# A change to a kernel

A Trainium2 kernel in raw Bass. Each change is traced through the code before it is run; then its result is given, and at the end why.

## The inputs

From the reference program:

~~~python
D_MODEL = 1024
BATCH = 1
SEQ = 512
DEPTH = 2
CTX_LEN = 256
GRID_W = 64
HEAD_DIM = 64
N_HEADS_A = (D_MODEL // 2) // HEAD_DIM
N_KV_A = N_HEADS_A // 4
GQA_GROUP = N_HEADS_A // N_KV_A
WINDOW = 128
BLOCK = 128
BAND = BLOCK + 2 * WINDOW
CONV_CH = D_MODEL // 4
CONV_W = 3
DIFF_DIM = 32
N_HEADS_C = (D_MODEL // 4) // (2 * DIFF_DIM)
N_EXPERTS = 16
EXPERT_FF = D_MODEL
CAPACITY_FACTOR = 2
ROPE_THETA = 10000.0
EPS = 1e-6
NEG_INF = -1e30
A_Q = N_HEADS_A * HEAD_DIM
A_KV = N_KV_A * HEAD_DIM
C_QK = N_HEADS_C * 2 * DIFF_DIM
C_V = N_HEADS_C * 2 * DIFF_DIM
PROJ_SPLITS = (A_Q, A_KV, A_KV, CONV_CH, CONV_CH, CONV_CH, C_QK, C_QK, C_V)
PROJ_DIM = A_Q + 2 * A_KV + 3 * CONV_CH + 2 * C_QK + C_V
MIX_DIM = A_Q + CONV_CH + C_V
kernel_name = 'hybrid_parallel_heads_ec_moe_dit'
_drawn_inputs = setup_inputs
def setup_inputs(seed: int = 0) -> dict:
    key = jax.random.key(seed)
    ks = jax.random.split(key, 20)
    D = D_MODEL
    f32 = jnp.float32
    def nrm(k, shape, s):
        return jax.random.normal(k, shape, f32) * s
    return {
        'x': nrm(ks[0], (BATCH, SEQ, D), 1.0),
        'c': nrm(ks[1], (BATCH, D), 1.0),
        'ctx': nrm(ks[2], (BATCH, CTX_LEN, D), 1.0),
        'c_ctx': nrm(ks[3], (D,), 1.0),
        'w_ada': nrm(ks[4], (DEPTH, D, 6 * D), 0.5 * D ** -0.5),
        'b_ada': nrm(ks[5], (DEPTH, 6 * D), 0.02),
        'norm1': 1.0 + nrm(ks[6], (DEPTH, D), 0.02),
        'norm2': 1.0 + nrm(ks[7], (DEPTH, D), 0.02),
        'w_in': nrm(ks[8], (DEPTH, D, PROJ_DIM), D ** -0.5),
        'w_out': nrm(ks[9], (DEPTH, MIX_DIM, D), MIX_DIM ** -0.5),
        'attn_sink': nrm(ks[10], (DEPTH, N_HEADS_A), 0.5),
        'conv_w': nrm(ks[11], (DEPTH, CONV_W, CONV_CH), CONV_W ** -0.5),
        'diff_lambda': nrm(ks[12], (DEPTH, 4, DIFF_DIM), 0.1),
        'diff_subln': 1.0 + nrm(ks[13], (DEPTH, 2 * DIFF_DIM), 0.02),
        'router': nrm(ks[14], (DEPTH, D, N_EXPERTS), D ** -0.5),
        'w_gate': nrm(ks[15], (DEPTH, N_EXPERTS, D, EXPERT_FF), D ** -0.5),
        'w_up': nrm(ks[16], (DEPTH, N_EXPERTS, D, EXPERT_FF), D ** -0.5),
        'w_down': nrm(ks[17], (DEPTH, N_EXPERTS, EXPERT_FF, D), EXPERT_FF ** -0.5),
        'norm_final': 1.0 + nrm(ks[18], (D,), 0.02),
    }
def setup_inputs(seed=0):
    import zlib
    import numpy as np
    out = dict(_drawn_inputs(seed))
    spreads = {}
    factors = {'norm1': 5.367,
     'norm2': 6.235,
     'attn_sink': 8.0,
     'diff_subln': 190.915,
     'norm_final': 23.819,
     'diff_lambda': 2.739}
    for name, (base, spread) in spreads.items():
        noise = np.random.default_rng([zlib.crc32(name.encode()), seed]).standard_normal(out[name].shape)
        drawn = base * np.exp(spread * noise) if base else spread * noise
        out[name] = __import__('jax').numpy.asarray(drawn.astype(out[name].dtype))
    for name, factor in factors.items():
        out[name] = (out[name] * factor).astype(out[name].dtype)
    return out
~~~

## The kernel

This version passes the check below. Parts that the changes do not touch are left out, as marked.

~~~python
import math
from contextlib import ExitStack
import numpy as np
import concourse.bass as bass
from concourse import mybir
F32 = mybir.dt.float32
F32R = mybir.dt.float32r
BF16 = mybir.dt.bfloat16
U32 = mybir.dt.uint32
ALU = mybir.AluOpType
ACT = mybir.ActivationFunctionType
AX_X = mybir.AxisListType.X
AX_XY = mybir.AxisListType.XY
P = 128
# ... lines 15 to 18 left out
RING = 12
# ... lines 20 to 26 left out
def rope_tables(seq):
# ... lines 28 to 39 left out
    tab = np.concatenate(parts, 1)
# ... lines 41 to 52 left out
def build_program(nc, x, ctx, w_ada, w_adat, w_ahead, c_rows, w_in, w_out, router, w_gate, w_up, w_down, norm_final, small_in, rope, numbers, out):
    DEPTH, D = w_adat.shape[0], x.shape[2]
    PROJ = 256 * w_in.shape[1]
    GROUPS = 12
    HEAD_GROUPS = w_ada.shape[1]
    SEQ, CTX = x.shape[1], ctx.shape[1]
    NX, NC = SEQ // P, CTX // P
    NB = NX + NC
    T = NB * P
    KD = D // P
    NE = router.shape[3]
# ... lines 64 to 78 left out
    def sem(name):
        return es.enter_context(nc.semaphore(name))
# ... lines 81 to 86 left out
    BIG = 7680
# ... lines 88 to 108 left out
    WK = BIG + 14592
    ropet = area(WK, NX, 192)
# ... lines 111 to 117 left out
    n_x = [area(BIG + at, D) for at in (7424, 8448, 10240)]
    n_n = [area(BIG + 11264 + D * n, D) for n in range(2)]
    n_j = area(BIG + 5376, D)
    AHEAD = 2
    ahead = area(BIG + 9472, AHEAD * P)
    ahead_no = area(BIG + 9728, AHEAD * P)
# ... lines 124 to 161 left out
    bcol = small[:, 62:158].rearrange("p (l k) -> p l k", l=DEPTH)
# ... lines 163 to 166 left out
    cs = sb("cs", [P, KD, 32])
# ... lines 168 to 183 left out
    rout = sb("rout", [P, DEPTH, KD, 2 * NE])
# ... lines 185 to 209 left out
    where = {}
    def plan(key, srcs):
        where[key] = len(units)
# ... lines 213 to 220 left out
    LONG_UNITS, LONG_SLOTS = w_adat.shape[1], 5
    AHEAD_UNITS = w_ahead.shape[1]
    assert 4 * HEAD_GROUPS == 2 * AHEAD_UNITS == 4 * NX
    LONG_CHUNK = 4 * HEAD_GROUPS
    LONG_CHUNKS = 2 * LONG_UNITS
# ... lines 226 to 228 left out
    for l in range(DEPTH):
# ... lines 230 to 235 left out
        turn = RING + len(EXTRA[l])
        plan(("exp", l), [None for m in range(UNITS_E * NE) if m % turn < RING])
# ... lines 238 to 250 stand in the diff
    TURN = [RING + len(x) for x in EXTRA]
    FIRST_IN_RING = 8
    def place_in_turn(l, u):
        if l == 0 or not FIRST_IN_RING <= u < RING + EARLY[l]:
# ... lines 255 to 284 left out
        before = sum(len(range(u % LONG_SLOTS, LONG_UNITS, LONG_SLOTS)) for j in range(l))
# ... lines 286 to 290 left out
    for l in range(DEPTH):
        assert sum(LONG_A[l]) + sum(LONG_D[l]) == LONG_CHUNKS * long_streams(l)
    def arrive(e, n):
# ... lines 294 to 301 stand in the diff
    s_col = sem("ada_col")
    s_lamx = sem("lambda_sums")
    dch = sem("dve_chain")
    ach = sem("act_chain")
    pch = sem("pool_chain")
# ... lines 307 to 319 stand in the diff
    s_end = sem("out_stored")
    chains = {"d": 0, "a": 0, "p": 0}
    def dlink(e, ins):
        chains["d"] += 1
        ins.then_inc(dch, 1)
        e.wait_ge(dch, chains["d"])
# ... lines 326 to 412 left out
    def signals(l):
# ... lines 414 to 422 left out
        s |= dict(dsq=2, dnorm=SQUARE_CHUNKS, dss=SQUARE_CHUNKS, drt=SQUARE_CHUNKS)
        s |= dict(cm=6 if l < DEPTH - 1 else 3, cx=3, ce=conv_results(l, 99))
        s |= dict.fromkeys("li".split(), 1)
        s |= dict.fromkeys("asub aexp aff aT pad rows ri".split(), len(list_groups(l)))
        s |= dict(gl=16, xtl=3, xsl=3) if l < DEPTH - 1 else dict(gl=0, xtl=0, xsl=0)
# ... lines 428 to 437 stand in the diff
        s |= {f"stn{j}": 16 * len(range(j, n, 2)) for j in range(2)}
        return s
# ... lines 440 to 448 left out
    LS = [Layer(l) for l in range(DEPTH)]
    def mixc(k):
        return convo[:, k - 4, :] if k in (4, 5) else hT[:, k, :]
    def toks(b):
        return slice(b * P, (b + 1) * P)
# ... lines 454 to 464 left out
        return h_n[t % 2] if l == DEPTH - 1 else o_n[t % 2]
# ... lines 466 to 474 stand in the diff
        return LS[l]("pb", t + 1) if t < NB - 1 else (free, spent(where[("winD", l)]) + 3)
    def conv_done(l, j, part):
        if part == "main":
            if l < DEPTH - 1:
                return LS[l]("cm", j + 1)
# ... lines 480 to 506 left out
    def _(sp):
        def load(n):
            if n >= RING:
                sp.wait_ge(free, spent(n) - RING + 1)
            src, k = units[n]
            sp.dma_start(slot(n, k), src).then_inc(landed[n % RING], 16)
        def load_long_ada(l, u):
# ... lines 514 to 524 stand in the diff
                    for j in range(AHEAD, 3):
                        sp.dma_start(n_x[j], res[toks(j), :]).then_inc(lead_in[j], 16)
                    for j in range(AHEAD, 3):
                        sp.wait_ge(*rows_landed(l, j))
                if n == where[("winD", l)]:
                    sp.wait_ge(free, spent(where[("winC", l, 0)] + LONG_SLOTS) - RING + 1)
                    if l == 0:
                        sp.dma_start(long_slot(l, LONG_SLOTS),
                                     c_rows.rearrange("(a s) k -> a s k", a=1).broadcast_to([P, 2, D])).then_inc(s_crow, 16)
                    else:
                        sp.wait_ge(s_crd, 16)
                        sp.dma_start(c_row(l, 0), silu_row[0:1, :].broadcast_to([P, D])).then_inc(s_crow, 16)
                    for u in range(2):
                        load_long_ada(l, u)
                if n == where[("winC", l, 0)]:
                    for u in range(2, LONG_UNITS):
                        load_long_ada(l, u)
                    sp.wait_ge(*long_summed(l, LONG_UNITS))
                    if l == 0:
                        sp.wait_ge(s_crd, 16)
                if l == DEPTH - 1 and n == where[("wout", l)] + 3:
                    sp.wait_ge(*LS[l]("S", 8 * nq(l)))
# ... lines 547 to 549 left out
            sp.wait_ge(*LS[l]("AV", 6 * nq(l)))
            sp.wait_ge(*LS[l]("dnorm", SQUARE_CHUNKS))
            def load_long(which, expert, m0):
                for q in range(4):
                    m = m0 + q
                    dst, sem_of, _ = long_place(l, m)
                    if m < TURN[l] and place_in_turn(l, m) < RING:
                        sp.wait_ge(free, spent(base) + place_in_turn(l, m) + 1 - RING)
                    elif m >= TURN[l]:
                        sp.wait_ge(free, spent(base) + m + 1 - TURN[l])
                    if m == RING + EARLY[l]:
                        sp.wait_ge(free, spent(where[("wout", l)]) + 4)
                        if l < DEPTH - 1:
                            sp.wait_ge(*LS[l]("gl", 16))
                            sp.wait_ge(*LS[l]("ot", nq(l)))
                            for j in range(3):
                                sp.wait_ge(*LS[l](f"stx{j}", 16 * len(range(j, nq(l), 3))))
                            for j in range(2):
                                sp.wait_ge(*LS[l](f"stn{j}", 16 * len(range(j, nq(l), 2))))
                    if l == DEPTH - 1 and m == TURN[l] - 1:
                        for j in range(2):
                            sp.wait_ge(*LS[l](f"stn{j}", 16 * len(range(j, nq(l), 2))))
                    sp.dma_start(dst.rearrange("p (k n) -> p k n", k=2), wv[which][expert, q]).then_inc(sem_of, 16)
# ... lines 573 to 579 left out
        sp.wait_ge(free, spent(where[("exp", DEPTH - 1)]) + FGAIN_UNIT + 1)
        sp.wait_ge(*long_place(DEPTH - 1, UNITS_E * NE - 1)[1:])
        sp.dma_start(fgain, norm_final.rearrange("(a n) -> a n", a=1).broadcast_to([P, D])).then_inc(s_nf, 16)
        for t in range(NX):
            sp.wait_ge(f_out, t + 1)
            sp.dma_start(out[0, toks(t), :], held[t]).then_inc(s_end, 16)
        sp.wait_ge(s_end, 16 * NX)
    @block.gpsimd
    def _(pool):
# ... lines 589 to 612 left out
        pool.affine_select(out=sel[:], in_=sel[:], compare_op=ALU.not_equal, fill=1.0, base=-96,
                           pattern=[[-1, NE]], channel_multiplier=1).then_inc(s_const, 1)
        for l in range(DEPTH):
            L = LS[l]
            def rows(b):
                if l == 0:
                    return x[0, toks(b), :] if b < NX else ctx[0, (b - NX) * P:(b - NX + 1) * P, :]
                return res[toks(b), :]
            if l:
                pool.wait_ge(*LS[l - 1]("sc", 16 * NE))
                pool.wait_ge(*LS[l - 1]("sk", 16 * NE))
# ... lines 624 to 632 stand in the diff
                pool.dma_start(silu_row.rearrange("(a s) k -> a s k", a=1), long_slot(0, LONG_SLOTS)[0:1]).then_inc(s_crd, 16)
            def load_ahead(u):
# ... lines 635 to 667 left out
            for t in range(nq(l)):
                if t == NX + 1:
                    latents_gathered()
                if l < DEPTH - 1:
                    pool.wait_ge(*L("x1", t + 1))
                    pool.dma_start(res[toks(t), :], o_x[t % 3]).then_inc(L[f"stx{t % 3}"], 16)
                pool.wait_ge(*L("oxn", t + 1))
                pool.dma_start(xnd[toks(t), :], row_n(l, t)).then_inc(L[f"stn{t % 2}"], 16)
# ... lines 676 to 686 left out
            if l == DEPTH - 1:
# ... lines 688 to 690 left out
                pool.dma_start(modrow[:], numbers.broadcast_to([P, SEQ])).then_inc(s_num, 16)
# ... lines 692 to 695 left out
            def gather():
                pool.indirect_dma_start(out=xg[l][0:n_tok, :], out_offset=None, in_=xnd,
                                        in_offset=bass.IndirectOffsetOnAxis(ap=gidx[0:n_tok, 0:1], axis=0)
                                        ).then_inc(L["gat"], 16)
            if l < DEPTH - 1:
# ... lines 701 to 703 left out
                pool.indirect_dma_start(out=xg[l][CAPX:CAP, :], out_offset=None, in_=xnd,
                                        in_offset=bass.IndirectOffsetOnAxis(ap=cidx[:, 0:1], axis=0)
                                        ).then_inc(L["gat"], 16)
# ... lines 707 to 709 left out
            pool.wait_ge(*L("gat", 16))
# ... lines 711 to 713 left out
            if l == DEPTH - 1:
                with pool.Fori(0, NE - 2) as e:
                    pool.wait_ge(*L("gat", e * 16 + 32))
                    pool.wait_ge(*L("xt", e + 2))
                    pool.tensor_copy(gidx[0:n_tok, :], iT[0:n_tok, bass.ds(e + 2, 1)]).then_inc(L["gi"], 1)
                    pool.wait_ge(*L("gi", e + 1))
# ... lines 720 to 725 left out
            def add_latent():
                pool.indirect_dma_start(out=halves_of,
                                        out_offset=bass.IndirectOffsetOnAxis(ap=sidx[:, 0:1], axis=0),
                                        in_=yg[l][:, 0:512], in_offset=None, compute_op=ALU.add
                                        ).then_inc(L["sc"], 16)
            def add_context():
                pool.indirect_dma_start(out=quarters_of,
                                        out_offset=bass.IndirectOffsetOnAxis(ap=sidx[:, 1:2], axis=0),
# ... lines 734 to 740 stand in the diff
                pool.wait_ge(*L("xt", e + 2))
                pool.tensor_copy(gidx[0:n_tok, :], iT[0:n_tok, bass.ds(e + 2, 1)]).then_inc(L["gi"], 1)
                pool.wait_ge(*L("gi", e * gi_e + 1))
# ... lines 744 to 746 left out
                pool.tensor_copy(sidx[:, 0:1], jT[:, 0, bass.ds(e, 1)]).then_inc(L["gi"], 1)
                if both:
                    pool.tensor_copy(sidx[:, 1:2], jT[:, 1, bass.ds(e, 1)]).then_inc(L["gi"], 1)
                pool.wait_ge(*L("gi", e * gi_e + gi_e))
# ... lines 751 to 758 left out
            for e in (NE - 2, NE - 1):
                plink(pool, pool.tensor_copy(sidx[:], jT[:, :, e]))
                if e == NE - 1:
                    for j in range(AHEAD):
                        pool.dma_start(n_x[j], res[toks(j), :]).then_inc(lead_in[j], 16)
                    for j in range(AHEAD):
                        pool.wait_ge(lead_in[j], 16)
# ... lines 766 to 770 left out
                pool.wait_ge(*L("sc", e * 16 + 16))
                idle(2).then_inc(L["yf"], 1)
    @block.scalar
# ... lines 774 to 780 stand in the diff
        act.wait_ge(s_lamx, 1)
        act.activation(lam2[:], lam2[:], ACT.Exp).then_inc(s_lam, 1)
        act.wait_ge(s_const, 1)
        for l in range(DEPTH):
            L = LS[l]
            def squared(t):
                act.wait_ge(*rows_landed(l, t))
                if l and t < AHEAD:
                    act.wait_ge(ahead_x, t + 1)
                alink(act, act.activation(n_j, n_x[t % 3], ACT.Square, accum_out=stat[:, 0, t:t + 1]))
# ... lines 791 to 797 stand in the diff
                    act.wait_ge(s_norm[0], l + 1)
                    act.wait_ge(*L("nt", t + 1))
                    for k in range(4, 8):
# ... lines 801 to 806 stand in the diff
                if i + 2 < NB:
                    squared(i + 2)
                if 1 <= i <= NB:
# ... lines 810 to 814 left out
                    if t < NX:
                        if t >= 1:
                            act.wait_ge(*L("rope", t))
# ... lines 818 to 831 left out
            for i in range(NB + 1):
# ... lines 833 to 842 left out
                if i >= 1 and i - 1 < nq(l):
                    t = i - 1
                    act.wait_ge(*L("tb", t + 1))
                    for r in range(0, P, HEAD):
                        for x in range(2):
# ... lines 848 to 853 stand in the diff
            def exponent(st, x):
                u = 2 * st.i + x
# ... lines 856 to 887 left out
            act.wait_ge(s_norm[1], l + 1)
            def second_gates_kept():
                n = 512 if l == DEPTH - 1 else 768
                act.wait_ge(*L("gx", 2 if l == DEPTH - 1 else 3))
                act.activation(g2row[l][:, 0:n], psum[:, 0:n], ACT.Copy).then_inc(L["g2e"], 1)
# ... lines 893 to 931 left out
            if l < DEPTH - 1:
                act.wait_ge(ahead_sum, 4 * AHEAD_UNITS)
# ... lines 934 to 947 left out
    def _(pe):
        mm, tr = pe.matmul, pe.transpose
        pe.wait_ge(s_const, 1)
        pe.wait_ge(s_cs, 1)
        def ada_mm(gi, at=0):
            l, g = ada_order[gi]
            if gi:
                pe.wait_ge(s_row, gi)
# ... lines 956 to 962 left out
        def ada_tr(gi, b=1):
            pe.wait_ge(s_row, gi + 1)
            if gi:
                pe.wait_ge(s_col, gi)
# ... lines 967 to 969 left out
        def turn_block(l, t):
            pe.wait_ge(*LS[l]("xn", t + 1))
            for k in range(KD):
                ins = tr(bank(k // 4, P, (k % 4) * P), n_n[t % 2][:, k * P:(k + 1) * P], ident[:])
            ins.then_inc(LS[l]["nt"], 1)
        for gi in range(4):
# ... lines 976 to 979 left out
        for l in range(DEPTH):
            L = LS[l]
            last = l == DEPTH - 1
            for i in range(NB + 2):
                if i < NB:
                    t = i
# ... lines 986 to 992 stand in the diff
                    t = i - 1
                    pe.wait_ge(*L("hd", t + 1))
                    pe.wait_ge(*L("ha", t + 1))
                    if t >= 2:
                        pe.wait_ge(*L("kvc", t - 1))
                        pe.wait_ge(*L("rope", min(t - 1, NX)))
                    for j in range(3):
# ... lines 1000 to 1004 left out
                        for k in range(KD):
                            ins = mm(dst, hT[:, k, toks(t)], slot(where[("winA", l)] + j, 8)[:, k, :], start=k == 0,
                                     stop=k == KD - 1)
                        if t == (NX if last and j < 2 else NB) - 1:
# ... lines 1009 to 1015 stand in the diff
                    if t < NX:
                        pe.wait_ge(*L("rope", t + 1))
# ... lines 1018 to 1031 left out
            for i in range(NB + 1):
                if i < NB:
                    t = i
                    if t < 2:
                        pe.wait_ge(*L("kvc", NB - 1 + t))
# ... lines 1037 to 1052 left out
                if i >= 1:
# ... lines 1054 to 1058 left out
                    if t == 0:
                        pe.wait_ge(*L("ke", NB))
# ... lines 1061 to 1136 left out
            def values(st):
# ... lines 1138 to 1158 left out
                        ins = mm(psum[64 * x:64 * x + 64, a0:a0 + P], v, PT[bufs[x]][:, n, :], start=n == 0,
                                 stop=n == len(st.blocks) - 1)
# ... lines 1161 to 1167 stand in the diff
                if ks[-1] == KD - 1:
                    ins.then_inc(L["gx"], 1)
            pe.wait_ge(*L("kde", NB))
# ... lines 1171 to 1196 left out
            def second_gates():
# ... lines 1198 to 1202 left out
                if not last:
                    for k in range(KD):
                        r0, c0 = 32 * (k // 2), 512 + (k % 2) * P
                        ins = mm(psum[r0:r0 + CAPC, c0:c0 + P], mod[:, l, 40 + k, 1:2].broadcast_to([P, CAPC]),
                                 ident[:], start=True, stop=True)
# ... lines 1208 to 1214 stand in the diff
                        arrive(pe, wo + k // 2)
                    if k == 6 and t in (0, nq(l) // 2):
                        pe.wait_ge(*L("dnorm", 2 if t == 0 else SQUARE_CHUNKS))
                    for n in range(2):
                        ins = mm(bank(2 * (t % 2) + n), mixc(k)[:, toks(t)], slot(wo + k // 2, 2)[:, k % 2, n * 512:(n + 1) * 512],
# ... lines 1220 to 1222 left out
                if t < nq(l) - 1 and ks[-1] == KD - 1:
                    ins.then_inc(L["po"], 1)
            def turned_rows(t):
                pe.wait_ge(*L("x1", t + 1))
                if t == 0:
                    pe.wait_ge(*L("gxe", 1 if last else 2))
# ... lines 1229 to 1234 left out
            def logit_parts(t):
                if t == 0:
                    pe.wait_ge(*L("gxe", 1 if last else 2))
# ... lines 1238 to 1265 left out
            for i in range(nq(l) + 1):
                if i < nq(l):
                    if i == 1:
                        pe.wait_ge(*L("gxe", 1))
# ... lines 1270 to 1289 left out
                if i == NX + 2:
                    pe.wait_ge(*L("g2e", 1))
# ... lines 1292 to 1304 left out
            pe.wait_ge(*L("g2e", 1))
            def turn_rows(e):
                pe.wait_ge(*L("gat", e * 16 + 16))
# ... lines 1308 to 1367 left out
            def turn_context():
                pe.wait_ge(*L("gat", 16))
# ... lines 1370 to 1467 left out
    def _(dve):
        tt, ts, stt = dve.tensor_tensor, dve.tensor_scalar, dve.scalar_tensor_tensor
# ... lines 1470 to 1489 left out
        dve.wait_ge(s_lamr, 16)
        lv = lamr.rearrange("p (a two d) -> p a two d", two=2, d=DIFF)
        dlink(dve, tt(lamp[:].rearrange("p l j d -> p (l j) d"), lv[:, :, 0, :], lv[:, :, 1, :], ALU.mult))
        dve.tensor_reduce(lam2[:].rearrange("p l j -> p (l j)"), lamp[:].rearrange("p l j d -> p (l j) d"),
                          axis=AX_X, op=ALU.add).then_inc(s_lamx, 1)
# ... lines 1495 to 1497 left out
        def ada_row(gi, b=0):
            l, g = ada_order[gi]
            if gi:
                dve.wait_ge(s_adaT, gi)
            dve.wait_ge(free, where[("ada", l, g)] + 2)
            dve.tensor_copy(modrow[:], bank(b)).then_inc(s_row, 1)
        def ada_col(gi, b=1):
            l, g = ada_order[gi]
            dve.wait_ge(s_adaT, gi + 1)
            parts = bank(b).rearrange("p (c j m) -> p c m j", c=4, j=4)
            dlink(dve, dve.tensor_reduce(modsum[:], parts[:, :, 0:2, :], axis=AX_X, op=ALU.add))
            tt(mod[:, l, 4 * g:4 * g + 4, :], modsum[:],
               bcol[:, l, 4 * g:4 * g + 4].unsqueeze(2).broadcast_to([P, 4, 2]), ALU.add).then_inc(s_col, 1)
            if g == 3:
                dve.wait_ge(s_col, gi + 1)
                norm_scales(l, 0, 2)
        def norm_scales(l, which, n):
            c0, n0 = (8, 32)[which], 16 + 16 * which + 8 * l
            stt(acol[:, l, which, :, 0:n], mod[:, l, c0:c0 + 8, 0:n], 1.0,
                pack[:, n0:n0 + 8].unsqueeze(2).broadcast_to([P, 8, n]), ALU.add, ALU.mult).then_inc(s_norm[which], 1)
        def long_sums(l, first, count):
            n = long_streams(l)
            for o in range(first, first + count):
# ... lines 1521 to 1529 left out
                stt(products[:, o % 3, :], long_slot(l, u % LONG_SLOTS)[:, j, :], 1.0, c_row(l, s), ALU.mult, ALU.mult,
                    accum_out=mod[:, l, LONG_CHUNK + c, s:s + 1]).then_inc(long_sum, 1)
# ... lines 1532 to 1539 stand in the diff
                dve.wait_ge(s_ahead_c, 16)
            dve.wait_ge(ahead_landed[u % AHEAD_SLOTS], 16 * (u // AHEAD_SLOTS + 1))
            for o in range(4 * u, 4 * u + 4):
# ... lines 1543 to 1545 left out
                stt(ahead_p[u == AHEAD_UNITS - 1][:, o % 2, :], ahead_w[u % AHEAD_SLOTS][:, c % 2, :], 1.0, ahead_c[:, s, :], ALU.mult, ALU.mult,
                    accum_out=mod[:, 1, c, s:s + 1]).then_inc(ahead_sum, 1)
# ... lines 1548 to 1556 stand in the diff
            dve.wait_ge(*L("rt", t + 1))
            dlink(dve, dve.reciprocal(stat[:, 2, t:t + 1], stat[:, 1, t:t + 1]))
            if t >= 2:
                dve.wait_ge(*L("nt", t - 1))
            ts(n_n[t % 2], n_x[t % 3], stat[:, 2, t:t + 1], None, ALU.mult).then_inc(L["xn"], 1)
# ... lines 1562 to 1569 stand in the diff
            S = tab[:, dim:2 * dim]
            s4 = src.rearrange("p (g ax half i) -> p g ax half i", ax=2, half=2, i=h)
# ... lines 1572 to 1577 left out
        for l in range(DEPTH):
# ... lines 1579 to 1582 left out
            for i in range(NB + 2):
                if i < NB:
                    t, s = i, stream(i)
                    dve.wait_ge(*L("nt", t + 1))
                    for k in range(4):
# ... lines 1588 to 1601 stand in the diff
                    C = swap_sin(bank(2 + t % 2), HW, HEAD, tab, rtmp)
                    dlink(dve, tt(rq[t % 2].rearrange("p (h d) -> p h d", d=HEAD),
                                  bank(2 + t % 2).rearrange("p (h d) -> p h d", d=HEAD),
                                  C.unsqueeze(1).broadcast_to([P, HW, HEAD]), ALU.mult))
                    dlink(dve, tt(rq[t % 2], rq[t % 2], rtmp, ALU.add))
# ... lines 1607 to 1612 left out
                    tt(rk[t % 2].rearrange("p (g two d) -> p g two d", g=NKV, two=2),
                       k_out.unsqueeze(2).broadcast_to(twice),
                       rtmp[:, 0:P].rearrange("p (g d) -> p g d", d=HEAD).unsqueeze(2).broadcast_to(twice), ALU.add
                       ).then_inc(L["rope"], 1)
# ... lines 1617 to 1621 left out
            for i in range(NB + 1):
                long_sums(l, sum(LONG_A[l]) + sum(LONG_D[l][:i]), LONG_D[l][i])
                if i < NX:
                    t = i
                    dve.wait_ge(*done_b(l, t))
                    if t < 2:
                        dve.wait_ge(*L("ta", NB))
                    else:
                        dve.wait_ge(*L("tb", t - 1))
                    dve.wait_ge(*(L("ropeb", t) if t else L("rope", NX)))
# ... lines 1632 to 1635 left out
                    tt(rq[t % 2], rq[t % 2], rtmp, ALU.add).then_inc(L["ropeb"], 1)
# ... lines 1637 to 1651 left out
                dve.tensor_reduce(smx[:, 0, u % 8:u % 8 + 1], scored(st, x), axis=AX_X if st.kind == "W" else AX_XY, op=ALU.max,
                                  negate=True).then_inc(L["nm"], 1)
# ... lines 1654 to 1660 stand in the diff
                    dlink(dve, tt(shift_prod, plain, mod[:, l, 24:32, s:s + 1].broadcast_to([P, KD, NE]), ALU.mult))
                    dlink(dve, dve.tensor_reduce(shift_part[:, NE * s:NE * s + NE], shift_prod.rearrange("p k e -> p e k"),
                                                 axis=AX_X, op=ALU.add))
                if not last:
                    dve.tensor_reduce(sel_ctx, ident[:].rearrange("p (j e) -> p e j", j=4)[:, NE:2 * NE, :], axis=AX_X, op=ALU.add)
# ... lines 1666 to 1700 left out
            for i in range(len(steps) + 4):
# ... lines 1702 to 1722 left out
                if 1 <= i <= len(steps) and steps[i - 1].kind == "D":
# ... lines 1724 to 1728 left out
                    stt(p0, p1, smx[:, 2, u + 1:u + 2], p0, ALU.mult, ALU.add).then_inc(L["scaled"], 1)
# ... lines 1730 to 1735 left out
            dve.wait_ge(*L("gx", 1 if last else 2))
            dve.tensor_copy(g1row[0], bank(gates_at(0), D)).then_inc(L["gxe"], 1)
# ... lines 1738 to 1743 left out
            if not last:
                dve.wait_ge(*L("dnorm", SQUARE_CHUNKS))
                dve.tensor_copy(g1row[1], bank(gates_at(1), D)).then_inc(L["gxe"], 1)
# ... lines 1747 to 1811 left out
            def context_placed():
                dve.wait_ge(*L("rows", 2))
                ts(cidx[:], ctx_i[0:CAPC, 0:1], float(SEQ), None, ALU.add)
                ts(iT[CAPX:CAP, :], ctx_i[CAPX:CAP, :], float(SEQ), None, ALU.add).then_inc(L["ri"], 1)
# ... lines 1816 to 1819 left out
            dve.wait_ge(*L("gxe", 1 if last else 2))
            dve.wait_ge(*L("dnorm", SQUARE_CHUNKS))
            for t in range(nq(l)):
# ... lines 1823 to 1834 left out
                tt(row_x(l, t), row_x(l, t), part, ALU.add).then_inc(L["x1"], 1)
# ... lines 1836 to 1886 left out
            def rows_out(e, units_done):
# ... lines 1888 to 1894 left out
                dve.tensor_copy(gcur[:, 0:n_set], gT[:, 0:n_set, e] if isinstance(e, int)
                                else gT[:, 0:n_set, bass.ds(e, 1)]).then_inc(L["gc"], 1)
# ... lines 1897 to 1903 stand in the diff
                    dve.wait_ge(*L("g2e", 1))
                if last:
# ... lines 1906 to 1918 left out
            def first_latents():
# ... lines 1920 to 1922 left out
                tt(c0, c0, mod[:, l, 24:32, 0:1].broadcast_to([P, 8, CAPX]), ALU.add).then_inc(L["xsl"], 1)
            def first_context():
# ... lines 1925 to 1929 left out
                tt(c1, c1, mod[:, l, 24:32, 1:2].broadcast_to([P, 8, CAPC]), ALU.add).then_inc(L["xs"], 1)
# ... lines 1931 to 1973 left out
            dve.wait_ge(*L("yg", e))
# ... lines 1975 to 1981 stand in the diff
            dve.wait_ge(*L("gc", e + 1))
            dve.wait_ge(last_lat, 1)
            stt(yg[l][:, 0:512], bank(6), gcur[:, 0:1], g2row[l][:, 0:512], ALU.mult, ALU.mult).then_inc(lat_yg, 1)
            for t in range(AHEAD):
                dve.wait_ge(ahead_mm, t + 1)
                dve.wait_ge(*rows_landed(l + 1, t))
                tt(n_x[t], n_x[t], bank(2 + 2 * t, D), ALU.add).then_inc(ahead_x, 1)
# ... lines 1989 to 1991 left out
        def final_sum(t):
            dve.wait_ge(*LS[-1]("sa", 2 * (NE - 2) + 1 + t + 1))
# ... lines 1994 to 1998 left out
            tt(rows_h, rows_h, halves, ALU.add).then_inc(f_sum, 1)
        dve.wait_ge(s_nf, 16)
        dve.wait_ge(*LS[-1]("ad", 2 * (NE - 2)))
# ... lines 2002 to 2042 left out
~~~

## The check

Each version is built for the chip and then run in the instruction-level simulator with its race detector on. The run must end, and the outputs must be finite and agree with the reference within bounds. A version can fail by a data race, a semaphore race, a deadlock, NaN or inf, wrong values, a read of memory that it has not written, or a refusal by the build. The simulator fills memory that was never written with NaN and refuses most reads of bytes that still belong to an earlier tile.

## Change 1, to the kernel above

~~~diff
--- before.py
+++ after.py
@@ -238,13 +238,11 @@
     ahead_sum = sem("ahead_sum")
     ahead_landed = [sem(f"ahead_landed{s}") for s in range(AHEAD_SLOTS)]
     s_ahead_c = sem("ahead_c_rows")
-    s_ahead_mod = sem("ahead_mod_complete")
     long_sum = sem("long_sum")
     long_landed = [sem(f"long_landed{s}") for s in range(LONG_SLOTS)]
     s_crow = sem("c_rows_loaded")
     s_crs = sem("c_rows_silu")
     s_crd = sem("silu_row_stored")
-    s_mod = sem("mod_complete")
     free = sem("ring_free")
     landed = [sem(f"ring_landed{s}") for s in range(RING)]
     extra_landed = [sem(f"extra_landed{s}") for s in range(EARLY[1] + len(LATE))]
@@ -294,8 +292,7 @@
         e.wait_ge(landed[n % RING], 16 * (n // RING + 1))
     s_const = sem("const_made")
     s_cload = sem("const_loaded")
-    s_rout = sem("router_loaded")
-    s_lamr = sem("lambdas_loaded")
+    s_lamr = sem("lambdas_then_router_loaded")
     s_cs = sem("silu_ready")
     s_row = sem("ada_row")
     s_adaT = sem("ada_transposed")
@@ -307,13 +304,14 @@
     s_norm = [sem("norm_scales1"), sem("norm_scales2")]
     s_lam = sem("lambda_ready")
     s_nf = sem("final_gain_loaded")
-    s_num = sem("numbers_loaded")
+    s_num = sem("first_then_all_numbers_loaded")
     f_sum = sem("final_summed")
-    s_ahead_no = sem("ahead_numbers_loaded")
     last_lat = sem("last_latents_down")
     lat_yg = sem("last_latents_gated")
     ahead_mm = sem("ahead_rows_summed")
     ahead_x = sem("ahead_rows_complete")
+    first_in = [sem(f"first_in{j}") for j in range(3)]
+    first_tab = sem("first_rope_table")
     lead_in = [sem(f"lead_in{j}") for j in range(3)]
     f_rms = sem("final_rms")
     f_out = sem("final_scaled")
@@ -428,10 +426,10 @@
         s |= dict.fromkeys("xt xm xs gc silu he th hs yg".split(), NE)
         gates = 3 if l < DEPTH - 1 else 2
         both = l < DEPTH - 1
-        s |= dict(tab=16, gx=gates, gxe=gates - 1, g2e=1, po=n - 1, gat=16 * NE, gc=NE)
+        s |= dict(tab=16 * (l > 0), gx=gates, gxe=gates - 1, g2e=1, po=n - 1, gat=16 * NE, gc=NE)
         s |= dict(sc=16 * NE, sk=16 * NE, yf=NE + 1, gi=3 * (NE - 2), sa=0, ad=0) if both else dict(
             sc=0, sk=0, yf=0, gi=NE - 2, sa=2 * NE + 1, ad=2 * NE)
-        s |= {f"nx{j}": 16 * len(range(j + 3 * (l > 0), NB, 3)) for j in range(3)}
+        s |= {f"nx{j}": 16 * len(range(j + 3, NB, 3)) for j in range(3)}
         s |= {f"{name}{j}": 16 * len(range(j, n, 3)) for j in range(3) for name in ("ox", "stx")}
         if l == DEPTH - 1:
             s |= {f"stx{j}": 0 for j in range(3)}
@@ -466,9 +464,11 @@
     def sums_at(blk, h):
         return 1 + 4 * (blk % 2) + 2 * h
     def rows_landed(l, t):
-        if l and t < 3:
-            return lead_in[t], 16 * l
-        return LS[l](f"nx{t % 3}", 16 * (t // 3 + (l == 0)))
+        if t < 3:
+            return (lead_in if l else first_in)[t], 16
+        return LS[l](f"nx{t % 3}", 16 * (t // 3))
+    def table_landed(l):
+        return LS[l]("tab", 16) if l else (first_tab, 16)
     def done_a(l, t):
         return LS[l]("pa", t + 1) if t < NB - 1 else (free, spent(where[("winA", l)]) + 3)
     def done_b(l, t):
@@ -514,11 +514,21 @@
             if u >= LONG_SLOTS:
                 sp.wait_ge(*long_summed(l, u - LONG_SLOTS + 1))
             sp.dma_start(long_slot(l, u % LONG_SLOTS), w_adat[l, u]).then_inc(long_landed[u % LONG_SLOTS], 16)
+        def first_rows(t):
+            sp.dma_start(n_x[t], x[0, toks(t), :]).then_inc(first_in[t], 16)
         n = 0
         sp.dma_start(small[:], small_in[:, 0:SMALL]).then_inc(s_cload, 16)
         for l in range(DEPTH):
             base = where[("exp", l)]
             while n < base:
+                if n == 2:
+                    first_rows(0)
+                if l == 0 and n == where[("winA", 0)]:
+                    first_rows(1)
+                if l == 0 and n == where[("winA", 0)] + 2:
+                    first_rows(2)
+                if l == 0 and n == where[("winA", 0)] + 3:
+                    sp.dma_start(ropet, rope).then_inc(first_tab, 16)
                 if l and n == where[("winA", l)] + 3:
                     sp.wait_ge(*LS[l - 1]("sc", 16 * NE))
                     sp.wait_ge(*LS[l - 1]("sk", 16 * NE))
@@ -624,9 +634,11 @@
             for t in range(NB):
                 if t >= 3:
                     pool.wait_ge(*L("xn", t - 2))
-                if t >= 3 or l == 0:
+                if t == 3 and l == 0:
+                    pool.wait_ge(landed[(where[("winA", 0)] + 2) % RING], 16)
+                if t >= 3:
                     pool.dma_start(n_x[t % 3], rows(t)).then_inc(L[f"nx{t % 3}"], 16)
-                if t == 2:
+                if t == 2 and l:
                     pool.dma_start(ropet, rope).then_inc(L["tab"], 16)
             if l == 0:
                 pool.wait_ge(s_crs, 1)
@@ -734,7 +746,7 @@
                                         in_=yg[l][:, 512:768], in_offset=None, compute_op=ALU.add
                                         ).then_inc(L["sk"], 16)
             both = l < DEPTH - 1
-            pool.dma_start(ahead_no, numbers[:, 0:AHEAD * P].broadcast_to([P, AHEAD * P])).then_inc(s_ahead_no, 16)
+            pool.dma_start(ahead_no, numbers[:, 0:AHEAD * P].broadcast_to([P, AHEAD * P])).then_inc(s_num, 16)
             gi_e = 3 if both else 2
             with pool.Fori(0, NE - 2) as e:
                 pool.wait_ge(*L("gat", e * 16 + 32))
@@ -774,7 +786,6 @@
     def _(act):
         act.dma_start(lamr, small_in[:, SMALL:SMALL + LAMBDAS]).then_inc(s_lamr, 16)
         act.wait_ge(s_const, 1)
-        act.dma_start(rout[:, :, :, 0:NE], router).then_inc(s_rout, 16)
         act.wait_ge(s_cload, 16)
         act.activation(cs[:, :, 0:2].rearrange("p k s -> p s k"), pack[:, 0:16].rearrange("p (s k) -> p s k", s=2),
                        ACT.Silu).then_inc(s_cs, 1)
@@ -791,7 +802,8 @@
                 act.activation(stat[:, 1, t:t + 1], stat[:, 0, t:t + 1], ACT.Sqrt, bias=eps[:], scale=1.0 / D
                                ).then_inc(L["rt"], 1)
             squared(0)
-            squared(1)
+            if l:
+                squared(1)
             for i in range(NB + 2):
                 if i < NB:
                     t, s = i, stream(i)
@@ -801,6 +813,8 @@
                         ins = act.activation(hT[:, k, toks(t)], bank(1, P, (k - 4) * P), ACT.Identity,
                                              bias=mod[:, l, k, s:s + 1], scale=acol[:, l, 0, k, s:s + 1])
                     ins.then_inc(L["ha"], 1)
+                if l == 0 and i == 0:
+                    squared(1)
                 if l == 0 and i == 1:
                     act.wait_ge(s_crow, 16)
                     act.activation(long_slot(0, LONG_SLOTS), long_slot(0, LONG_SLOTS), ACT.Silu).then_inc(s_crs, 1)
@@ -848,6 +862,8 @@
                             ins = act.activation(qd[x][r:r + HEAD, :, toks(t)], psum[HEAD * x:HEAD * x + HEAD, 3072:3328]
                                                  .rearrange("p (a m) -> p a m", a=2), ACT.Copy, scale=DIFF ** -0.5)
                     ins.then_inc(L["qde"], 1)
+            if l == 0:
+                act.dma_start(rout[:, :, :, 0:NE], router).then_inc(s_lamr, 16)
             act.wait_ge(*L("ropeb", NX))
             act.wait_ge(*L("tb", NB))
             steps = ATT[l]
@@ -986,7 +1002,7 @@
                     if t >= 1:
                         pe.wait_ge(*L("hd", t))
                         pe.wait_ge(*L("ha", t))
-                    inside_first = l > 0 and t == 1
+                    inside_first = t == 1
                     if (t or l) and not inside_first:
                         turn_block(l, t)
                 if 1 <= i <= NB:
@@ -1009,7 +1025,7 @@
                             ins.then_inc(free, 1)
                         elif j == 2:
                             ins.then_inc(L["pa"], 1)
-                        if l and t == 0 and j == 0:
+                        if t == 0 and j == 0:
                             turn_block(l, 1)
                 if i >= 2:
                     t = i - 2
@@ -1161,7 +1177,7 @@
                 ins.then_inc(L["AV"], 1)
             def first_gates(r, ks):
                 if ks[0] == 0:
-                    pe.wait_ge(s_mod, l + 1)
+                    pe.wait_ge(s_norm[1], l + 1)
                 for k in ks:
                     ins = mm(bank(gates_at(r), P, k * P), mod[:, l, 16 + k, r:r + 1].broadcast_to([P, P]), ident[:],
                              start=True, stop=True)
@@ -1208,7 +1224,7 @@
                 ins.then_inc(L["gx"], 1)
             wo = where[("wout", l)]
             if l == 0:
-                pe.wait_ge(s_rout, 16)
+                pe.wait_ge(s_lamr, 32)
             def mixed_rows(t, ks):
                 for k in ks:
                     if t == 0 and k % 2 == 0:
@@ -1532,8 +1548,7 @@
             if count and first + count == LONG_CHUNKS * n:
                 dve.wait_ge(*long_summed(l, LONG_UNITS))
                 m = mod[:, l, LONG_CHUNK:, 0:n]
-                tt(m, m, bcol[:, l, LONG_CHUNK:].unsqueeze(2).broadcast_to([P, LONG_CHUNKS, n]), ALU.add).then_inc(s_mod, 1)
-                dve.wait_ge(s_mod, l + 1)
+                dlink(dve, tt(m, m, bcol[:, l, LONG_CHUNK:].unsqueeze(2).broadcast_to([P, LONG_CHUNKS, n]), ALU.add))
                 norm_scales(l, 1, n)
         def ahead_sums(u):
             if u == 0:
@@ -1548,9 +1563,7 @@
             if u == AHEAD_UNITS - 1:
                 dve.wait_ge(ahead_sum, 4 * AHEAD_UNITS)
                 m = mod[:, 1, 0:2 * AHEAD_UNITS, :]
-                tt(m, m, bcol[:, 1, 0:2 * AHEAD_UNITS].unsqueeze(2).broadcast_to([P, 2 * AHEAD_UNITS, 2]), ALU.add
-                   ).then_inc(s_ahead_mod, 1)
-                dve.wait_ge(s_ahead_mod, 1)
+                dlink(dve, tt(m, m, bcol[:, 1, 0:2 * AHEAD_UNITS].unsqueeze(2).broadcast_to([P, 2 * AHEAD_UNITS, 2]), ALU.add))
                 norm_scales(1, 0, 2)
         def normed(l, t):
             L = LS[l]
@@ -1562,8 +1575,8 @@
         for gi in range(4):
             ada_row(gi, 2)
             ada_col(gi, 3)
-            if gi in (1, 2):
-                normed(0, gi - 1)
+            if gi == 1:
+                normed(0, 0)
         dve.wait_ge(s_norm[0], 1)
         def swap_sin(src, n, dim, tab, tmp):
             h = dim // 4
@@ -1588,14 +1601,14 @@
                         ins = ts(hT[:, k, toks(t)], bank(0, P, k * P), acol[:, l, 0, k, s:s + 1], mod[:, l, k, s:s + 1],
                                  ALU.mult, ALU.add)
                     ins.then_inc(L["hd"], 1)
-                if i + 1 < NB and (i or l):
+                if i + 1 < NB:
                     normed(l, i + 1)
                 long_sums(l, sum(LONG_A[l][:i]), LONG_A[l][i])
                 if 1 <= i <= NB and i - 1 < NX:
                     t = i - 1
                     dve.wait_ge(*done_a(l, t))
                     if t == 0:
-                        dve.wait_ge(*L("tab", 16))
+                        dve.wait_ge(*table_landed(l))
                     if t >= 2:
                         dve.wait_ge(*L("ta", t - 1))
                     tab = ropet[:, t, 0:2 * HEAD]
@@ -1654,7 +1667,7 @@
             def weights(st):
                 return [prob[(2 * st.i + x) % NPROB][:, 0:st.keys] for x in range(2)]
             def router_made():
-                dve.wait_ge(s_rout, 16)
+                dve.wait_ge(s_lamr, 32)
                 dve.wait_ge(s_norm[1], l + 1)
                 plain = rout[:, l, :, 0:NE]
                 for s in range(1 if last else 2):
@@ -1897,7 +1910,7 @@
                 dve.wait_ge(*L("gc", e + 1))
                 if last:
                     if isinstance(e, int) and e == 0:
-                        dve.wait_ge(s_num, 16)
+                        dve.wait_ge(s_num, 32)
                     ts(last_onehot if ends else onehot, modrow[:], gcur[:, 1:2], gcur[:, 0:1], ALU.is_equal, ALU.mult)
                 dve.wait_ge(free, units_done)
                 if isinstance(e, int) and e == 0:
@@ -1975,7 +1988,7 @@
             if last:
                 rows_out(e, unit_no(l, e, DOWN_LAST + 4))
                 continue
-            dve.wait_ge(s_ahead_no, 16)
+            dve.wait_ge(s_num, 16)
             ts(ahead, ahead_no, token[:, e:e + 1], None, ALU.is_equal)
             dve.wait_ge(*L("yf", e + 1))
             dve.tensor_copy(gcur[:, 0:n_set], gT[:, 0:n_set, e]).then_inc(L["gc"], 1)
~~~

### Trace

1. Hunks in order.
 - Semaphores `s_ahead_mod`, `s_mod`, `s_rout`, `s_ahead_no` go. `s_lamr` and `s_num` each take a second load. `first_in` (3) and `first_tab` (1) arrive.
 - `signals`: `tab` is 0 in layer 0, and `nx{j}` counts from block 3 in both layers.
 - `rows_landed` and `table_landed` choose the new semaphores.
 - SP loads `n_x[0..2]` and `ropet` in layer 0.
 - Pool drops those loads and adds a wait on `landed` before row 3.
 - `ahead_no` signals `s_num`.
 - ACT: the router DMA moves after the second projection loop; layer 0's `squared(1)` moves inside i=0.
 - PE: `turn_block(l, 1)` is inside the matmuls of t=0 in both layers; `first_gates` waits on `s_norm[1]`; the router wait is `s_lamr` 32.
 - DVE: two `dlink`s replace private semaphores; `normed(0, 1)` moves to i=0; waits are renamed.

2. Semaphore count: four removed, 3+1 added, so none net. The 256 semaphores on the core, of which some are reserved, are no tighter.

3. Counts. NX=4, NC=2, NB=6. `nx0`, `nx1`, `nx2` each get one load per layer (rows 3, 4, 5), and `16 * len(range(j + 3, NB, 3))` is 16. `rows_landed` gives `16 * (t // 3)` = 16 for t=3..5. For t<3 it gives 16 on `first_in` or `lead_in`; each is loaded once. In layer 1 the old target `16 * l` was also 16. `tab` has one increment, in layer 1, and layer 0 declares 0. These agree.

4. SP's loads. HEAD_GROUPS is 4 by the assert, and `where[("ada", l, g)] + 2` shows two units per group, so with four ada groups first the units 0..7 are ada and `winA` is 8, 9, 10. SP issues units 0, 1, row 0, units 2..7, row 1, units 8, 9, row 2, unit 10, then `ropet`. `load` waits on `free` only for n >= 12, so nothing there blocks. `if n == 2` has no layer test, but `n` is set to 0 once before the layer loop, so it fires once. `ropet` precedes the `winD` block's `free` wait even if n=11 starts `winD`.

5. Could the moved loads overwrite bytes in use? Before, Pool wrote `n_x[0..2]` and `ropet` with no wait in the printed loop at l=0; SP also has none. `n_x` spans BIG+7424..9472 and 10240..11264, and `ahead` 9472..9984 lies between. The next writer of `n_x[0]` is Pool's row 3, after `xn` 1. `xn` 1 follows `rt` 1 and so ACT's wait on `first_in[0]`: write, reads, write are chained. Rows 4 and 5 go the same way through `xn` 2 and 3. SP already writes `n_x[j]` from `res` in layer 1, so that kind of transfer is in use. `rope` into `ropet` has a dtype declared in left-out lines; a cast would need GpSimd by the Trainium skill, and nothing printed shows one.

6. Pool's `landed[(8 + 2) % 12]` = `landed[10]` at 16. Could unit 22's increments meet it? Unit 22 needs `free` past unit 10's release. Unit 10 (j=2) is released by PE at t = NB-1 = 5, which needs `hd` 6, `xn` 6 and row 5, loaded by Pool after this very wait. The later increments are therefore caused by the wait, so there is no semaphore race. Unit 10's load waits on nothing, so there is no hang either.

7. The reordered start in layer 0, by hand.
 - ACT: `squared(0)` gives `rt` 1. DVE at gi=1 runs `normed(0, 0)`: `xn` 1. PE's layer-0 first turn sits in a left-out initial loop and still needs only `xn` 1; it gives `nt` 1. DVE finishes gi=3: `s_norm[0]` 1.
 - i=0: ACT waits `s_norm[0]` 1 and `nt` 1, writes its half (`ha` 1), runs `squared(1)` (`rt` 2), then `squared(2)` (`rt` 3). DVE waits `nt` 1, gives `hd` 1, then `normed(0, 1)` on `rt` 2: `xn` 2, before any `long_sums`.
 - PE i=1: `hd` 1, `ha` 1, skips the turn, runs j=0 for block 0, then `turn_block(0, 1)` on `xn` 2: `nt` 2. j=2 then gives `pa` 1.
 - DVE i=1: `nt` 2, `hd` 2, `normed(0, 2)` on `rt` 3, later `done_a(0, 0)` = `pa` 1. None of `pa` 1's prerequisites lies after that wait.
 - i=2: PE needs `hd` 2, `ha` 2, `xn` 3; all are available. ACT's `squared(3)` at i=1 needs Pool's row 3, after `xn` 1 and unit 10.
 - Last: `normed(0, 5)` at i=4 is called once; i=5 is excluded by `i + 1 < NB`. Every block 0..5 is normed exactly once, and `rt` order is still 1..6.
 No cycle.

8. Does the moved turn collide in PSUM? `turn_block` writes banks 0 and 1. Their readers for block 0 are DVE (`hd` 1) and ACT (`ha` 1), both waited before block 0's matmuls. The matmul `dst` line is left out, but DVE reads q from `bank(2 + t % 2)`, and layer 1 has the same interleave. `n_n[1]` has its first writer at `xn` 2 and its first reader after it.

9. ACT at i=1 waits `s_crow`; SP supplies it after a `free` wait. Does that wait need ACT's i=1? Its count is in elided helpers and its line is unchanged; the moved loads precede it on SP and depend on nobody. Pool reaches `s_crs` after rows 3..5, whose `xn` 1..3 do not need Pool's store.

10. `s_lamr` shared. DVE waits 16 before making `lam2` and `s_lamx`. ACT waits `s_lamx` 1 long before issuing the router DMA. So the second 16 cannot help meet the first wait, a hazard the Trainium skill names for two in-flight DMAs on one semaphore. PE and DVE then wait for 32, all bytes of both. ACT's issue needs `tb` up to the last query block, which precedes the attention steps on PE and DVE, so the waiters do not block it. `rout` has its own `sb`, and its two printed readers wait 32.

11. `s_num` shared. `ahead_no` adds the first 16 in layer 0. Layer 1's `modrow` load follows Pool's wait on `LS[0]("sc", 16 * NE)` and the layer-1 `oxn` waits, which DVE's layer-0 tail precedes; DVE's wait of 16 is therefore over. The wait of 32 then means both landed. The ahead load must not run in layer 1; with `sc=0` there that tail cannot run, so the left-out lines must leave it, as the old single count needed.

12. `s_mod` replaced. `dlink` completes the bias add before `norm_scales(l, 1, n)` issues, and that `stt` increments `s_norm[1]` once per layer. `first_gates` at `l + 1` therefore sees `mod` complete through DVE's own wait; this respects the Trainium skill's warning that a same-engine read after write needs a semaphore. The ahead path is alike; `ahead_sums` indexes Python lists with `u`, so its `dlink` is not under a register loop variable.

13. `table_landed(0)` is waited by DVE at t=0 before the first read of `ropet`; the later reads, `ropeb` included, are on the same engine. Layer 1's reload comes after Pool's layer-0 `sc` wait.

14. Nothing found fails. The riskiest new access is Pool's extra wait on `landed[10]`, closed by unit 22 needing `free` from t=5, whose row 5 Pool loads afterwards. The remaining doubt is in left-out uses of removed names and dtypes. The forecast is a pass.

Verdict before the run: it passes the check (chance of passing: 90 in 100).

### Result

The version passed the check. It also gave the right result on a Trainium2 chip.

## Why change 1 passed

A near version failed with a data race:

~~~text
RaceCondition: Single-core race (core 0)
WRITE(cs) without proper synchronization with prior op WRITE(cs) which is Pool instruction #10, but this WRITE is only synchronized with Pool instructions through #4.
Prior Instruction I-967 :  PL Memset out=[dt.float32@cs_set:[[256, 128], [1, 256]]] mode=Const constant=0 
Current Instruction I-1339 : ACT Activation wait:S[const_loaded]>=16 out=[dt.float32@cs_set:[[256, 128], [1, 2], [32, 8]]] in=[dt.float32@small_set:[[174, 128], [1, 16]], 0, 1, 0] func=ActivationFunctionType.Silu  update:S[silu_ready]++1
~~~

From that version to this one (the hunks that bear on the fault; 18 others are left out):

~~~diff
--- before.py
+++ after.py
@@ -786,4 +786,5 @@
     def _(act):
         act.dma_start(lamr, small_in[:, SMALL:SMALL + LAMBDAS]).then_inc(s_lamr, 16)
+        act.wait_ge(s_const, 1)
         act.wait_ge(s_cload, 16)
         act.activation(cs[:, :, 0:2].rearrange("p k s -> p s k"), pack[:, 0:16].rearrange("p (s k) -> p s k", s=2),
~~~

The easiest break is the one that follows the removed router DMA. After its `lamr` DMA, ACT's queue had `act.wait_ge(s_const, 1)`, router DMA, `act.wait_ge(s_cload, 16)`, then the Silu into `cs[:, :, 0:2]`. The first wait looks as if it served only the DMA, yet it also orders the Silu after Pool's fill of `cs`. Change 1 moves the DMA and keeps the wait.

The near version dropped it. Its message names the pair: Pool instruction #10, a Memset of all 256 columns of `cs` to 0, and the ACT Activation that waits only on `const_loaded` and increments `silu_ready`. That semaphore covers SP's load of `small`, not Pool's memset, so ACT was synchronized with Pool only through #4. A late memset could zero the Silu values; that outcome was not run.

The memset line is left out; the message supplies it. The deciding rule comes from the code and the message: two writes by different engines need a wait that covers the first. The passing run shows that `s_const` covers it. Its increment rides on Pool's `affine_select`, and the Trainium skill says that a Pool instruction completes only when all eight cores are done.

The other new orders hold too: each `first_in` semaphore has one load, and `s_lamr` and `s_num` get their second 16 after the wait for 16.

The trace in hindsight. The range 9472..9984 that step 5 gives to `ahead` holds `ahead_no` as well. Steps 3, 6, 7, 10 and 12 carry the forecast, and their counts recompute: 16 per `nx`, unit 22 behind unit 10, six calls of `normed` in layer 0, `s_lamr` at 32. What is missing is the kept `act.wait_ge(s_const, 1)`: the trace records only that the router DMA moved, and step 14 names Pool's `landed[10]` wait as riskiest, while the near run failed at `cs`. Step 5 left the dtype of `rope` open, step 8 the matmul `dst`, and step 11 inferred from left-out lines that the ahead load stays out of layer 1; the passing build and run settle these for the check, and the chip run gave the right result.

To carry over. When an instruction is moved away from behind a wait, list every later access on that engine that the wait also orders, here the Silu into `cs` after Pool's memset, before deciding whether the wait may go with it.
